# A change to a kernel

A Trainium2 kernel in raw Bass. Each change is traced through the code before it is run; then its result is given, and at the end why.

## The inputs

From the reference program:

~~~python
D_MODEL = 1024
BATCH = 1
SEQ = 256
DEPTH = 2
N_A_LAYERS = DEPTH // 2
N_B_LAYERS = DEPTH - N_A_LAYERS
QB = 128
DA_HEAD_DIM = 64
DA_HEADS = D_MODEL // (2 * DA_HEAD_DIM)
DA_QK = DA_HEADS * 2 * DA_HEAD_DIM
DA_V = DA_HEADS * 2 * DA_HEAD_DIM
DA_IN = 2 * DA_QK + DA_V + DA_V
LAMBDA_INIT = tuple(0.8 - 0.6 * math.exp(-0.3 * l) for l in range(N_A_LAYERS))
SB_HEAD_DIM = 64
SB_HEADS = D_MODEL // SB_HEAD_DIM
SB_W = SB_HEADS * SB_HEAD_DIM
SB_IN = SB_W + SB_W
ROPE_THETA = 500000.0
ROT_DIM = DA_HEAD_DIM // 4
RMS_EPS = 1e-6
N_AB_LAYERS = (DEPTH + 1) // 2
N_C_LAYERS = DEPTH // 2
M_HEADS = 4
M_QK_DIM = 64
M_V_DIM = 128
M_CHUNK = 64
GATE_SOFTCAP = 15.0
G_HEADS = 4
G_K_DIM = 128
G_V_DIM = 128
G_CHUNK = 64
SHORT_CONV = 4
C_HEADS = 8
C_K_DIM = D_MODEL // C_HEADS
C_V_DIM = D_MODEL // C_HEADS
C_CHUNK = 32
D_FF = 2816
FFN_CONV = 3
EPS = 1e-6
M_QK = M_HEADS * M_QK_DIM
M_V = M_HEADS * M_V_DIM
G_QK = G_HEADS * G_K_DIM
G_V = G_HEADS * G_V_DIM
def setup_inputs(seed=0):
    out = dict(first_inputs(seed))
    for name, value in second_inputs(seed + 1).items():
        if name != "x":
            out[name + "_2"] = value
    return out
def setup_inputs(seed=0):
    import zlib
    import numpy as np
    out = dict(_drawn_inputs(seed))
    spreads = {}
    factors = {'a_q_norm': 3.567,
     'a_k_norm': 3.083,
     'a_lk2': 8.0,
     'a_subln': 2.781,
     'kv_norm': 4.094,
     'b_norm': 3.904,
     'norm_gains_2': 3.275,
     'ab_m_norm_2': 8.0,
     'ab_g_a_log_2': 8.0,
     'ab_g_dt_bias_2': 3.098,
     'ab_g_norm_2': 8.0,
     'c_lb_logits_2': 8.0,
     'c_norm_2': 8.0,
     'ffn_conv_b_2': 8.0}
    for name, (base, spread) in spreads.items():
        noise = np.random.default_rng([zlib.crc32(name.encode()), seed]).standard_normal(out[name].shape)
        drawn = base * np.exp(spread * noise) if base else spread * noise
        out[name] = __import__('jax').numpy.asarray(drawn.astype(out[name].dtype))
    for name, factor in factors.items():
        out[name] = (out[name] * factor).astype(out[name].dtype)
    return out
~~~

## The kernel

This version passes the check below. Parts that the changes do not touch are left out, as marked.

~~~python
import itertools
import math
import numpy as np
import concourse.bass as bass
from concourse import mybir
F32 = mybir.dt.float32
F32R = mybir.dt.float32r
I32 = mybir.dt.int32
ALU = mybir.AluOpType
ACT = mybir.ActivationFunctionType
AX = mybir.AxisListType
P = 128
D = 1024
S = 256
ST = S // P
KT = D // P
NC = 512
# ... lines 18 to 25 left out
LEVELS = [1, 2, 4, 8, 16, 32, 64]
NEG = -1.0e30
NEAR, FAR = 32, 5
HB = 64
PK = 2
PIECE = PK * NC
# ... lines 32 to 36 left out
    at = 0
# ... lines 38 to 49 left out
def _const():
    at = 0
    for name, n in [("ident", P), ("causal_neg", P), ("cos", ST * ROT // 2), ("sin", ST * ROT // 2), ("upper", P),
                    ("after", P), ("sb_neg", P), ("neg_ones", P), ("ones", P), ("sb_mask", 3 * P), ("sb_bias", 3 * P),
                    ("levels", HB * (len(LEVELS) - 1)), ("ident64", HB), ("select", 4 * P), ("near", 16 * FAR), ("near_ident", NEAR)]:
# ... lines 55 to 59 left out
def constant_table():
# ... lines 61 to 63 left out
        at, n = CONST[name]
# ... lines 65 to 76 left out
    rb, cb = r % HB, np.arange(HB)[None, :]
# ... lines 78 to 95 left out
    at = 0
# ... lines 97 to 100 left out
N_PAR = _par()
FFN_LAG = 2
def small_parameters(a):
    cols, par = np.zeros((P, 6 * P), np.float32), np.zeros((P, N_PAR), np.float32)
    def put(name, value):
        v = value.reshape(-1, P)
        cols[:, ROW[name]:ROW[name] + v.shape[0]] = v.T
# ... lines 108 to 137 left out
    return cols, par, np.ascontiguousarray(gates.reshape(KT, P, 16).transpose(1, 0, 2).reshape(P, -1))
A_OUT = [(0, 0), (0, 1), (1, 0), (1, 1), (0, 2), (0, 3), (1, 2), (1, 3)]
def weight_pieces(a):
    pieces = []
    def quarter(w, col, i):
        pieces.append(w[i * PK * P:(i + 1) * PK * P, col:col + NC].reshape(PK, P, NC).transpose(1, 0, 2))
    def chunks(w, first, n):
        for c in range(n):
            for i in range(4):
                quarter(w, first + c * NC, i)
    def out(w):
        for c, i in A_OUT:
            quarter(w, c * NC, i)
# ... lines 151 to 161 left out
    for c in (0, 2, 1, 3, 4, 5, 6, 7):
        chunks(wa, c * NC, 1)
# ... lines 164 to 169 left out
    for c in (1, 0, 2):
        chunks(wab, AB_GQKV + c * NC, 1)
# ... lines 172 to 186 left out
class Engine:
    def __init__(self, nc, queue, name):
        self.queue, self.done, self.value = queue, nc.alloc_semaphore(f"{name}_done"), {}
# ... lines 190 to 192 left out
    def mark(self, *step):
        self.count += 1
        if step:
            self.value[step] = self.count
        return 1
    def also(self, *step):
        self.value[step] = self.count
    def wait_ge(self, other, *step):
        value = other.value.get(step, 1)
        if self.met.get(other.done.name, 0) < value:
            self.met[other.done.name] = value
            self.q.wait_ge(other.done, value)
def build(nc, a, out):
# ... lines 206 to 232 left out
    cols = sb("cols", 6 * P)
# ... lines 234 to 237 left out
    psum = nc.alloc_psum_tensor("psum", [P, 8, NC], F32)
    def c_(name, lo=0, hi=None):
        at, n = CONST[name]
        return const[:, at + lo:at + (n if hi is None else hi)]
    def col(name, j=0):
        k = ROW[name]
        return cols[:, k + j:k + j + 1]
# ... lines 245 to 265 left out
    def blk(j):
        return slice((j % 2) * P, (j % 2 + 1) * P)
# ... lines 268 to 284 left out
    def dve_lo():
# ... lines 286 to 290 left out
        dve.q.tensor_tensor(w_lo[i % SPLIT][:, :], raw[i % RAW][:, :], w_hi[i % SPLIT][:, :].bitcast(F32),
                            ALU.subtract).then_inc(dve.done, dve.mark("lo", i))
# ... lines 293 to 297 left out
    def mm(o, lhs, rhs, start=True, stop=True, loose=False):
        kw = {"skip_group_check": True} if loose else {}
        return pe.q.matmul(o, lhs, rhs, start=start, stop=stop, **kw)
# ... lines 301 to 313 left out
    def pe_quarter(name, c, i, kind, src_t, u, pair, free=(), free1=()):
        banks = [2 * pair, 2 * pair + 1]
        n, s = pe_take()
        hi, lo = (view(w[s], 0, PK, NC) for w in (w_hi, w_lo))
# ... lines 318 to 321 left out
        for b in range(2):
# ... lines 323 to 325 left out
            for kk in range(PK):
# ... lines 327 to 330 left out
                else:
                    for f in (2 * b, 2 * b + 1):
                        fs = slice(f * P, (f + 1) * P)
# ... lines 334 to 339 left out
        if i == KT // PK - 1:
            pe.also("half1", name, c)
# ... lines 342 to 344 left out
    def act_token_half(name, c, dst, pair, norm=None):
# ... lines 346 to 350 left out
        act.q.activation(dst[:, 0], psum[:, 2 * pair, :], ACT.Copy, scale=scale).then_inc(
            act.done, act.mark("ev", name, c))
    def dve_token_half(name, c, dst, pair, norm=None):
        dve.wait_ge(pe, "half1", name, c)
        if norm:
            dve.wait_ge(act, "rstd", norm, 1)
            dve.q.tensor_scalar(dst[:, 1], psum[:, 2 * pair + 1, :], norm_rstd[norm][1], None, ALU.mult).then_inc(
                dve.done, dve.mark("ev", name, c))
        else:
            dve.q.tensor_copy(dst[:, 1], psum[:, 2 * pair + 1, :]).then_inc(dve.done, dve.mark("ev", name, c))
    def act_feature_half(name, c, dst, pair, scale=1.0):
        act.wait_ge(pe, "half0", name, c)
        act.q.activation(dst[:, 0:2, :], psum[:, 2 * pair, :].rearrange("p (f t) -> p f t", f=2), ACT.Copy,
                         scale=scale).then_inc(act.done, act.mark("ev", name, c))
    def dve_feature_half(name, c, dst, pair, scale=1.0):
        dve.wait_ge(pe, "half1", name, c)
        dve.q.tensor_scalar(dst[:, 2:4, :], psum[:, 2 * pair + 1, :].rearrange("p (f t) -> p f t", f=2), scale, None,
# ... lines 368 to 371 left out
    def act_rstd(sums, n, dst, *step, eps=eps1):
        act.wait_ge(pool, "eps")
        act.q.activation(dst, sums, ACT.Ln, scale=1.0 / n, bias=eps).then_inc(act.done, act.mark("ln", *step))
        act.wait_ge(act, "ln", *step)
        act.q.activation(dst, dst, ACT.Exp, scale=-0.5).then_inc(act.done, act.mark("rstd", *step))
# ... lines 377 to 379 left out
        sums, rstd = norm_sums[name], norm_rstd[name]
# ... lines 381 to 407 left out
    def dve_feature_rms(name, c, dst, pair, scale, norm):
        dve.wait_ge(dve, "rms_row", norm)
        for b in range(2):
            dve.wait_ge(pe, f"half{b}", name, c)
            dve.q.scalar_tensor_tensor(dst[:, 2 * b:2 * b + 2, :],
# ... lines 413 to 415 left out
    def pe_feature(name, src, kk, ready, bank=None):
# ... lines 417 to 432 left out
    def dve_feature(name, kk, dsts, bank=None):
        b = 4 + kk if bank is None else bank
        dve.wait_ge(act, "hi", name, kk)
        for (hi, lo), gain in dsts:
            for j in range(2):
                k, x = 2 * kk + j, psum[:, b, j * S:(j + 1) * S]
                if gain:
                    last = dve.q.scalar_tensor_tensor(lo[:, k, :], x, gain(k), hi[:, k, :].bitcast(F32), ALU.mult,
                                                      ALU.subtract)
                else:
                    last = dve.q.tensor_tensor(lo[:, k, :], x, hi[:, k, :].bitcast(F32), ALU.subtract)
# ... lines 444 to 465 left out
    def dve_head_norm(name, dst, o, gates, heads, sq, ready):
        sums, rstd = head_sums[name], head_rstd[name]
        for step in ready:
            dve.wait_ge(*step)
        for t in range(ST):
            dve.q.tensor_tensor(dst[:, t], o[:, t], gates[:, t], ALU.mult).then_inc(dve.done, dve.mark("gated", name, t))
        for t in range(ST):
            dve.wait_ge(act, "square", name, t)
            dve.q.tensor_reduce(sums[:, t, :], sq[:, t], AX.X, ALU.add).then_inc(dve.done, dve.mark("sums", name, t))
        dve.wait_ge(act, "rstd", name)
        for t in range(ST):
            dve.wait_ge(dve, "gated", name, t)
            dve.q.tensor_tensor(dst[:, t], dst[:, t], rstd[:, t, :].unsqueeze(2).broadcast_to([P, heads, P]),
                                ALU.mult).then_inc(dve.done, dve.mark("heads", name, t))
    def dve_add(name, c):
        for t in range(ST):
            dst = x_res[:, t, c * NC:(c + 1) * NC]
            dve.wait_ge(pe, f"half{t}", name, c)
            dve.q.tensor_tensor(dst, psum[:, 2 * c + t, :], dst, ALU.add).then_inc(
# ... lines 485 to 530 left out
    def sp_program():
        sp.q.dma_start(x_res[:, 1, :], a["x"][0, P:2 * P, :]).then_inc(in_x[1], 16)
        sp.q.dma_start(cols[:, 0:8], a["cols"][:, 0:8]).then_inc(in_first, 16)
        for i in range(n_pieces):
# ... lines 535 to 543 left out
            elif i == 8:
                sp.q.dma_start(cols[:, 8:], a["cols"][:, 8:]).then_inc(in_rows, 16)
# ... lines 546 to 553 left out
        sp.q.dma_start(out[0, P:2 * P, NC:D], x_res[:, 1, NC:D]).then_inc(out_written, 16)
# ... lines 555 to 557 left out
    qk_sq = [view(scr, 6 * P + i * 1024, ST, NC) for i in range(2)]
# ... lines 559 to 576 left out
    tile_cols = [slice(0, P), slice(P, 3 * P)]
    A_TURN_BANK = (4, 6, 2, 2)
    def a_chunk(c):
        return proj[:, :, A_COLS[c] * NC:(A_COLS[c] + 1) * NC]
# ... lines 581 to 583 left out
        at = 4 * A_COLS[c]
# ... lines 585 to 635 left out
    def act_a_turned(c):
        act.wait_ge(pe, "A.turned", c)
        act.q.activation(a_feat(c)[:, :, 0:P], b4(A_TURN_BANK[c]), ACT.Copy, scale=qk_col[:, c % 2:c % 2 + 1]).then_inc(
            act.done, act.mark("A.qkT", c))
    def dve_a_turned(c):
        dve.wait_ge(pe, "A.turned", c)
        dve.q.tensor_scalar(a_feat(c)[:, :, P:S], b4(A_TURN_BANK[c] + 1), qk_col[:, c % 2:c % 2 + 1], None,
                            ALU.mult).then_inc(dve.done, dve.mark("A.qkT", c))
    def dve_a_sum(c):
        dve.wait_ge(act, "A.qk_sq", c)
        dve.q.tensor_reduce(qk_sum[:, c], qk_sq[c % 2].rearrange("p t (g d) -> p t g d", d=DA_DIM), AX.X,
                            ALU.add).then_inc(dve.done, dve.mark("A.qk_sum", c))
    def dve_a_rope(c):
# ... lines 649 to 661 left out
        dve.q.tensor_tensor(t1, parts[:, 0], parts[:, 1], ALU.subtract)
        dve.q.tensor_tensor(t2, parts[:, 2], parts[:, 3], ALU.add).then_inc(dve.done, dve.mark("A.rope", c))
    def pe_a_scores(h):
# ... lines 665 to 671 left out
        rows = [slice(64 * c, 64 * c + 64) for c in range(2)]
# ... lines 673 to 691 left out
    def pe_a_values(h):
        z, vh = h % 2, slice(h * P, (h + 1) * P)
# ... lines 694 to 732 left out
    def dve_a_mixed(h):
# ... lines 734 to 743 left out
        for t in range(ST):
            last = dve.q.scalar_tensor_tensor(mixed[z][:, tile_cols[t]], probs[z][:, 1, tile_cols[t]],
                                              ratio[:, z, t:t + 1], probs[z][:, 0, tile_cols[t]], ALU.mult, ALU.add)
# ... lines 747 to 752 left out
    def pair_cols(e):
        return slice(e * S, (e + 1) * S)
# ... lines 755 to 763 left out
    def dve_a_pair_sum(e):
        dve.wait_ge(act, "A.ao_sq", e)
        dve.q.tensor_reduce(ao_sum[:, e], head_sq[e % 2].rearrange("p t (h n) -> p t h n", n=P), AX.X,
                            ALU.add).then_inc(dve.done, dve.mark("A.ao_sum", e))
# ... lines 768 to 903 left out
    def dve_a_lambda():
        dve.wait_ge(act, "A.lam_e")
        dve.q.tensor_tensor(neg_lam, lam_e[:, 1:2], lam_e[:, 0:1], ALU.subtract).then_inc(
            dve.done, dve.mark("A.neg_lam"))
        dve.wait_ge(dve, "A.neg_lam")
        dve.q.tensor_scalar(neg_lam, neg_lam, LAMBDA_INIT, None, ALU.subtract).then_inc(dve.done, dve.mark("A.lam"))
    def dve_a_parameters():
        dve.q.wait_ge(in_gain, 16)
        dve.q.wait_ge(in_first, 32)
        for at in (0, 64):
# ... lines 914 to 923 left out
        dve.q.tensor_reduce(lam_s, lam_p, AX.X, ALU.add).then_inc(dve.done, dve.mark("A.lam_s"))
# ... lines 925 to 1023 left out
    def b_tokens(c):
        return bv_tok[:, :, (c % 2) * NC:(c % 2 + 1) * NC]
    def b_gates(c):
        return b_gate[:, 4 * (c % 2):4 * (c % 2) + 4, :]
    def pe_b_quarter(n):
        if n < 16:
# ... lines 1030 to 1032 left out
            pe.also("B.quarter", n)
# ... lines 1034 to 1047 left out
    def pe_b_scores(hp):
# ... lines 1049 to 1051 left out
        rows = [slice(64 * c, 64 * c + 64) for c in range(2)]
# ... lines 1053 to 1064 left out
    def pe_b_value(hp):
        i, bank = hp % 2, 2 + hp % 2
# ... lines 1067 to 1071 left out
        heads = [(c, slice(64 * c, 64 * c + 64), slice((2 * hp + c) * 64, (2 * hp + c) * 64 + 64)) for c in range(2)]
# ... lines 1073 to 1078 left out
    def yb_tiles(kk):
        return slice(2 * kk, 2 * kk + 2)
# ... lines 1081 to 1085 left out
    def dve_yb(kk):
        dve.wait_ge(act, "hi", "yb", kk)
        dve.q.tensor_tensor(u2_t[1][:, yb_tiles(kk), :], by_t[:, yb_tiles(kk), :],
                            u2_t[0][:, yb_tiles(kk), :].bitcast(F32), ALU.subtract).then_inc(
# ... lines 1090 to 1118 left out
    def dve_b_log(hp):
# ... lines 1120 to 1122 left out
        dve.q.scalar_tensor_tensor(stick[hp % 2], sb_z[hp % 2], 0.0, pair_bcast("sb_bias"), ALU.min,
                                   ALU.add).then_inc(dve.done, dve.mark("B.log", hp))
    def dve_b_plus(hp):
# ... lines 1126 to 1129 left out
        dve.q.scalar_tensor_tensor(soft[i], sb_z[i], 0.0, work[i], ALU.max, ALU.add).then_inc(
# ... lines 1131 to 1136 left out
    B_PARTS = (slice(0, 4), slice(4, 6), slice(6, 8))
    def dve_b_gated(part):
        tiles = B_PARTS[part]
# ... lines 1140 to 1148 left out
    lg = cols[:, ROW["lb"]:ROW["lb"] + 16].rearrange("p (l k) -> p l k", l=2)
# ... lines 1150 to 1152 left out
    def dve_lower_bounds():
# ... lines 1154 to 1156 left out
        dve.q.tensor_tensor(lbe, lg, lbm.unsqueeze(1).broadcast_to([P, 2, 8]), ALU.subtract).then_inc(
            dve.done, dve.mark("C.lb0"))
        dve.wait_ge(act, "C.lb")
        dve.q.tensor_tensor(lbs, lbe[:, 0, :], lbe[:, 1, :], ALU.add).then_inc(dve.done, dve.mark("C.lb1"))
# ... lines 1161 to 1166 left out
        dve.q.tensor_tensor(lb, lbe[:, 0, :], lbe[:, 1, :], ALU.add).then_inc(dve.done, dve.mark("C.lb4"))
        dve.wait_ge(dve, "C.lb4")
        dve.q.tensor_tensor(lb, lb, lbe[:, 0, :], ALU.subtract).then_inc(dve.done, dve.mark("C.lb5"))
# ... lines 1170 to 1172 left out
        dve.q.tensor_scalar(q_scale, lb, -1.0, 1.0, ALU.mult, ALU.add).then_inc(dve.done, dve.mark("C.lb7"))
# ... lines 1174 to 1313 left out
    o_gate = view(big, 1032, ST, NC)
    g_gate = view(big, 2056, ST, NC)
# ... lines 1316 to 1324 left out
    gu, gu_f = view(scr, 0, 4, ST, P), view(scr, 0, 2, NC)
# ... lines 1326 to 1328 left out
    at_ = view(scr, 3072, 8, P)
    at_near, at_far = view(scr, 4096, 8, HB), view(scr, 4608, 8, HB)
    cm = [view(scr, 5120 + i * 512, 8, HB) for i in range(2)]
    v_new, rhs = view(scr, 4096, ST, 4, P), view(scr, 5120, ST, 4, P)
    xb = view(scr, 6144, 2, 2, 4, HB)
    o_raw = view(scr, 6144, ST, 4, P)
    xt = view(scr, 7168, 8, P)
    yy = view(scr, 8192, 8, HB)
# ... lines 1337 to 1345 left out
    LAST = len(LEVELS) - 1
    K_, Q_, V_, M_ = range(4)
    AB_PAIR = (0, 1, 0, 1, 0, 1, 1)
    def quad(buf, q):
        return buf[:, 4 * q:4 * q + 4, :]
    def b4(b):
        return psum[:, b, :].rearrange("p (j n) -> p j n", n=P)
    def level_mask(i):
        return c_("levels", i * HB, (i + 1) * HB)
    def row_bcast(rows_of, h, dst):
        return mm(dst, c_("select", h * P, (h + 1) * P)[0:4, :], rows_of[0:4, :])
# ... lines 1357 to 1370 left out
    def dve_gate_w():
        dve.wait_ge(act, "AB.gate_w")
        dve.q.tensor_tensor(gate_lo[:, :, :], gate_w[:, :, :], gate_hi[:, :, :].bitcast(F32), ALU.subtract).then_inc(
# ... lines 1374 to 1390 left out
    def dve_gate_tokens():
        dve.wait_ge(pe, "AB.g_tok")
        dve.q.wait_ge(in_gain, 16)
        for t in range(ST):
            dve.wait_ge(act, "rstd", "n00", t)
            last = dve.q.scalar_tensor_tensor(g_tok[:, t, :], psum[:, 5, t * 16:(t + 1) * 16], norm_rstd["n00"][t],
                                              gate_bias, ALU.mult, ALU.add)
# ... lines 1398 to 1413 left out
    def dve_gates():
        dve.wait_ge(act, "AB.b_exp")
        dve.q.tensor_scalar(beta, beta, 1.0, None, ALU.add).then_inc(dve.done, dve.mark("AB.b_one"))
        dve.wait_ge(act, "AB.a_exp")
        dve.q.tensor_scalar(a_s, a_pos, 2.0, None, ALU.add).then_inc(dve.done, dve.mark("AB.a_two"))
# ... lines 1419 to 1428 left out
        for term in (15, 13, 11, 9, 7, 5, 3):
            dve.wait_ge(dve, "AB.series", term + 2)
            dve.q.scalar_tensor_tensor(a_log1, a_log1, 1.0 / term, a_s2, ALU.add, ALU.mult).then_inc(
                dve.done, dve.mark("AB.series", term))
        dve.wait_ge(dve, "AB.series", 3)
        dve.q.scalar_tensor_tensor(a_log1, a_log1, 1.0, a_s, ALU.add, ALU.mult).then_inc(
# ... lines 1435 to 1438 left out
        dve.q.scalar_tensor_tensor(a_log1, g_tok[:, :, 8:12], 0.0, a_log1, ALU.max, ALU.add).then_inc(
# ... lines 1440 to 1450 left out
    def dve_u():
# ... lines 1452 to 1455 left out
        dve.q.scalar_tensor_tensor(a_tok, th[:, :, 0:4], 15.0, u_tok, ALU.mult, ALU.add).then_inc(
# ... lines 1457 to 1471 left out
    def dve_enm():
        dve.wait_ge(pe, "AB.c_tok")
        dve.q.tensor_tensor(enm, u_tok, tok_heads(psum[:, 4, 0:8]), ALU.subtract).then_inc(dve.done, dve.mark("AB.enm"))
# ... lines 1475 to 1484 left out
        tiles, taps, stride, base = CONV[c]
# ... lines 1486 to 1489 left out
    def dve_taps_of(c, fs):
        tiles, taps, stride, base = CONV[c]
        for tap in (2, 1, 0):
            back = 3 - tap
            for f in fs:
# ... lines 1495 to 1498 left out
                dst = cv[:, tiles + f, :]
                dve.q.scalar_tensor_tensor(dst[:, back:], raw_cv[c % 2][:, f, 0:S - back],
                                           col(taps, tap * stride + base + f), dst[:, back:], ALU.mult,
                                           ALU.add).then_inc(dve.done, dve.mark("tap", c, tap, f))
        dve.also("conv", c)
    def act_v_product(n):
        tiles, taps, stride, base = CONV[V_]
# ... lines 1506 to 1508 left out
        else:
            act.wait_ge(pool, "AB.add", 0)
# ... lines 1511 to 1514 left out
    def pool_v_add(n):
        pool.wait_ge(act, "AB.product", n)
        pool.wait_ge(act, "tap3", V_, 3)
        if n:
            pool.wait_ge(pool, "AB.add", n - 1)
        dst = gv[:, :, n + 1:]
        pool.q.tensor_tensor(dst, dst, taps_out[n % 2][:, :, 0:S - n - 1], ALU.add).then_inc(
            pool.done, pool.mark("AB.add", n))
        if n == 2:
            pool.also("conv", V_)
    def act_conv_silu(c):
        tiles = CONV[c][0]
# ... lines 1527 to 1540 left out
        last.then_inc(pe.done, pe.mark("AB.ss", c))
    def pe_gsum():
        pe.wait_ge(pool, "AB.gu")
        pe.wait_ge(dve, "rms_row", "n00")
        for i in range(2):
            last = mm(psum[:, 6 + i, :], c_("after"), gu_f[:, i, :])
        last.then_inc(pe.done, pe.mark("AB.gsum"))
    def pe_eg():
        pe.wait_ge(dve, "AB.gate")
        mm(psum[:, 5, 0:4], c_("upper"), gate[:, 1, :]).then_inc(pe.done, pe.mark("AB.eg"))
    def act_eg():
        act.wait_ge(pe, "AB.eg")
        act.q.activation(eg, psum[:, 5, 0:4], ACT.Exp).then_inc(act.done, act.mark("AB.eg"))
    def act_rk():
        act.wait_ge(pe, "AB.ss", K_)
        act.wait_ge(pool, "eps")
        act.q.activation(ln_rk, tok_heads(psum[:, 5, 8:16]), ACT.Ln, bias=eps1).then_inc(act.done, act.mark("AB.ln_ss"))
        act.wait_ge(act, "AB.ln_ss")
        act.q.activation(ln_rk, ln_rk, ACT.Copy, scale=-0.5).then_inc(act.done, act.mark("AB.ln_rk"))
        act.wait_ge(act, "AB.ln_rk")
        act.q.activation(rk, ln_rk, ACT.Exp).then_inc(act.done, act.mark("AB.rk"))
    def act_dg():
        act.wait_ge(pe, "AB.gsum")
        act.wait_ge(act, "AB.ln_rk")
        for h in range(4):
            for t in range(ST):
                last = act.q.activation(dg[:, 2 * h + t, :], psum[:, 6 + h // 2, (h % 2) * S + t * P:][:, 0:P], ACT.Exp,
                                        bias=ln_rk[:, t, h:h + 1])
            if h % 2:
                last.then_inc(act.done, act.mark("AB.dg", h // 2))
    def dve_b_rk():
        dve.wait_ge(act, "AB.rk")
        dve.wait_ge(dve, "AB.beta")
        dve.q.tensor_tensor(b_rk, beta, rk, ALU.mult).then_inc(dve.done, dve.mark("AB.b_rk"))
        dve.wait_ge(act, "AB.eg")
        dve.wait_ge(dve, "AB.b_rk")
        dve.q.tensor_tensor(b_eg, b_rk[:, 1, :], eg, ALU.mult).then_inc(dve.done, dve.mark("AB.b_eg"))
    def pe_b_rows():
        pe.wait_ge(dve, "AB.b_rk")
        pe.wait_ge(dve, "AB.enm")
        for t in range(ST):
            last = tr(psum[0:4, 4, t * P:(t + 1) * P], b_rk[:, t, :])
        last.then_inc(pe.done, pe.mark("AB.b_rows"))
    def dve_b_rows():
        dve.wait_ge(pe, "AB.b_rows")
        dve.q.tensor_copy(b_row[0:4, :], psum[0:4, 4, 0:S]).then_inc(dve.done, dve.mark("AB.b_row"))
    def pe_b_bcast():
        pe.wait_ge(dve, "AB.b_row")
        for q in range(2):
            pe.wait_ge(act, "AB.dg", q)
            for h in (2 * q, 2 * q + 1):
                last = row_bcast(b_row, h, psum[:, 6 + q, (h % 2) * S:(h % 2 + 1) * S])
            last.then_inc(pe.done, pe.mark("AB.b_bcast", q))
    def pe_kk():
        pe.wait_ge(act, "cv", K_)
        pe.wait_ge(act, "AB.rk")
        pe.wait_ge(act, "AB.eg")
        pe.wait_ge(dve, "AB.b_row")
        for j in range(8):
            last = mm(psum[:, 4 + j // 4, (j % 4) * P:(j % 4 + 1) * P], gk[:, j // 2, blk(j)], gk[:, j // 2, blk(j)])
            if j % 4 == 3:
                last.then_inc(pe.done, pe.mark("AB.kk", j // 4))
    def dve_at():
        for q in range(2):
            dve.wait_ge(act, "AB.dg", q)
            dve.wait_ge(pe, "AB.b_bcast", q)
            dve.q.tensor_tensor(quad(at_, q), quad(dg, q), b4(6 + q), ALU.mult).then_inc(
# ... lines 1608 to 1616 stand in the diff
        for q in range(2):
            pe.wait_ge(dve, "AB.at0", q)
            for j in range(4 * q, 4 * q + 4):
                last = mm(psum[:, 6 + q, (j % 4) * P:(j % 4 + 1) * P], gk[:, j // 2, blk(j)], gq[:, j // 2, blk(j)])
            last.then_inc(pe.done, pe.mark("AB.kq", q))
    def pe_k_t():
        pe.wait_ge(dve, "AB.at", 1)
        for h in range(4):
            last = tr(psum[:, 5, h * P:(h + 1) * P], gk[:, h, 0:P])
        last.then_inc(pe.done, pe.mark("AB.k_t"))
    def dve_attn():
        for q in range(2):
            dve.wait_ge(pe, "AB.kq", q)
            dve.q.tensor_tensor(quad(attn, q), quad(dg, q), b4(6 + q), ALU.mult).then_inc(
                dve.done, dve.mark("AB.attn", q))
    def dve_kd():
        dve.wait_ge(pe, "AB.k_t")
        for h in range(4):
            last = dve.q.tensor_scalar(kd[:, h, :], psum[:, 5, h * P:(h + 1) * P], dg[:, 2 * h, P - 1:P], None, ALU.mult)
        last.then_inc(dve.done, dve.mark("AB.kd"))
    def dve_eps_q():
        dve.wait_ge(pe, "AB.ss", Q_)
# ... lines 1639 to 1644 stand in the diff
        return xb[:, q, 1, j, :]
    def h4(b, half=0):
        return psum[:, b, 4 * HB * half:4 * HB * (half + 1)].rearrange("p (j n) -> p j n", n=HB)
    def pe_cm_t():
        pe.wait_ge(pool, "AB.cm", 0)
        for q in range(2):
            pe.wait_ge(dve, *(("AB.kd",) if q else ("AB.eps_q",)))
            for j in range(4):
                for g in halves:
                    last = mm(h4(4 + q)[g, j, :], cm[0][g, 4 * q + j, :], ident[g, g])
            last.then_inc(pe.done, pe.mark("AB.cm_t", q))
    def dve_level0():
        id64 = c_("ident64").unsqueeze(1).broadcast_to([P, 4, HB])
        for q in range(2):
# ... lines 1659 to 1678 stand in the diff
            act.wait_ge(pe, "AB.cx", i, q)
            act.q.activation(quad(yy, q)[g], h4(4 + q)[g], ACT.Copy).then_inc(act.done, act.mark("AB.yy", i, q))
    def pe_xy(i):
        for q in range(2):
# ... lines 1683 to 1698 stand in the diff
            dst = xb[:, q].rearrange("p x j n -> p (x j n)")
            dve.q.tensor_tensor(dst, dst, psum[:, 6 + q, :], ALU.subtract).then_inc(dve.done, dve.mark("AB.xx", i, q))
    def act_xt():
        for q in range(2):
            act.wait_ge(dve, "AB.xx", LAST - 1, q)
        for g in halves:
            last = act.q.activation(xt.rearrange("p (q j) n -> p q j n", q=2)[g, :, :, g], xb[g, :, 1], ACT.Copy)
        last.then_inc(act.done, act.mark("AB.xt"))
    def dve_xt():
        for q in range(2):
            dve.wait_ge(pe, "AB.xy", LAST, q)
            dve.q.tensor_scalar(quad(xt, q)[0:HB, :, HB:P], h4(4 + q)[0:HB], -1.0, None, ALU.mult).then_inc(
                dve.done, dve.mark("AB.xt", q))
    def pool_xt():
        pool.wait_ge(pool, "AB.cm", 5)
        pool.q.memset(xt[HB:P, :, 0:HB], 0.0).then_inc(pool.done, pool.mark("AB.xt0"))
    def pool_cm(i):
        if i == 0:
            for q in range(2):
                pool.wait_ge(dve, "AB.at", q)
        elif i == 2:
            pool.wait_ge(dve, "AB.xx", 0, 1)
            pool.wait_ge(pe, "AB.cm_t", 1)
        elif i > 2:
            pool.wait_ge(pe, "AB.cx", i - 2, 1)
        pool.q.tensor_tensor(cm[i % 2], at_near, level_mask(i).unsqueeze(1).broadcast_to([P, 8, HB]), ALU.mult).then_inc(
            pool.done, pool.mark("AB.cm", i))
    def pe_cb():
        for step in ab_evicted(4):
            pe.wait_ge(*step)
        for h in range(4):
            last = row_bcast(c_row, h, psum[:, h // 2, (h % 2) * S:(h % 2 + 1) * S])
        last.then_inc(pe.done, pe.mark("AB.cb"))
    def dve_dm():
        dve.wait_ge(pe, "AB.cb")
        for c in (2, 3):
            dve.wait_ge(dve, "ev", "AB", c)
        dve.wait_ge(dve, "conv", M_)
        dve.wait_ge(act, "tap3", M_, 3)
        dve.wait_ge(act, "AB.product", 2)
        for h in range(M_HEADS):
            cb = psum[:, h // 2, (h % 2) * S:(h % 2 + 1) * S]
            dve.q.tensor_scalar(dm[:, h, 0:S], cb, a_tok[:, 0, h:h + 1], 0.0, ALU.subtract, ALU.max)
            last = dve.q.tensor_scalar(dm[:, h, S:384], cb[:, P:S], a_tok[:, 1, h:h + 1], 0.0, ALU.subtract, ALU.max)
        last.then_inc(dve.done, dve.mark("AB.dm"))
    def act_dm():
        act.wait_ge(dve, "AB.dm")
        act.q.activation(dm, dm, ACT.Exp, scale=-1.0).then_inc(act.done, act.mark("AB.dm"))
    def dve_dm_causal():
        diag = dm.rearrange("p h (j n) -> p h j n", n=P)[:, :, 0:3:2, :]
        dve.wait_ge(act, "AB.dm")
        dve.q.tensor_tensor(diag, diag, c_("upper").unsqueeze(1).unsqueeze(1).broadcast_to([P, 4, 2, P]),
                            ALU.mult).then_inc(dve.done, dve.mark("AB.dm_causal"))
    def pe_m_scores(e):
        pe.wait_ge(act, "cv", M_)
        pe.wait_ge(dve, *(("AB.hm", 0) if e else ("AB.dm",)))
        heads = [(h, slice(64 * (h % 2), 64 * (h % 2) + 64), psum[:, h % 2, 0:384]) for h in (2 * e, 2 * e + 1)]
        for h, r, sc in heads:
            mm(sc[:, 0:S], cv[r, 2 + h // 2, 0:P], cv[r, h // 2, :])
        for h, r, sc in heads:
            mm(sc[:, S:384], cv[r, 2 + h // 2, P:S], cv[r, h // 2, P:S]).then_inc(pe.done, pe.mark("AB.sc", h))
    def dve_m_scores(e):
        dve.wait_ge(dve, "AB.dm_causal")
        for h in (2 * e, 2 * e + 1):
            dve.wait_ge(pe, "AB.sc", h)
            dve.q.scalar_tensor_tensor(dm[:, h, :], psum[:, h % 2, 0:384], 64 ** -0.5, dm[:, h, :], ALU.mult,
                                       ALU.mult).then_inc(dve.done, dve.mark("AB.st", h))
    def pe_m_values(e):
        pe.wait_ge(pool, "AB.v1")
        for h in (2 * e, 2 * e + 1):
            pe.wait_ge(dve, "AB.st", h)
            o = psum[:, h % 2, 0:2 * (P + 1)]
            mm(o[:, 0:P + 1], dm[:, h, 0:P], v1[:, 0, h, :])
            mm(o[:, P + 1:], dm[:, h, P:S], v1[:, 0, h, :], True, False)
            mm(o[:, P + 1:], dm[:, h, S:384], v1[:, 1, h, :], False, True).then_inc(pe.done, pe.mark("AB.mo", h))
    def dve_m_out(e):
        hs = slice(2 * e, 2 * e + 2)
# ... lines 1776 to 1784 left out
            dve.done, dve.mark("AB.den_max", e))
        dve.wait_ge(dve, "AB.den_max", e)
        dve.q.reciprocal(den[:, :, hs], den[:, :, hs]).then_inc(dve.done, dve.mark("AB.den_inv", e))
        dve.wait_ge(dve, "AB.den_inv", e)
        for t in range(ST):
            last = dve.q.tensor_tensor(hm[:, t, hs], o[:, t, :, 0:P],
                                       den[:, t, hs].unsqueeze(2).broadcast_to([P, 2, P]), ALU.mult)
        last.then_inc(dve.done, dve.mark("AB.hm", e))
    def act_m_square():
        act.wait_ge(dve, "AB.hm", 1)
        act.q.activation(m_sq, hm, ACT.Square).then_inc(act.done, act.mark("square", "M"))
    def dve_m_gated():
        dve.wait_ge(act, "ev", "AB", 5)
        dve.wait_ge(dve, "AB.hm", 1)
        dve.wait_ge(pool, "conv", V_)
        dve.q.scalar_tensor_tensor(by_head(ym[:, :, 0:NC]), by_head(o_gate), 1.0, hm, ALU.add, ALU.mult).then_inc(
            dve.done, dve.mark("gated", "M"))
    def dve_m_sums():
        dve.wait_ge(act, "square", "M")
        dve.q.tensor_reduce(head_sums["M"], m_sq, AX.X, ALU.add).then_inc(dve.done, dve.mark("sums", "M"))
    def act_m_rstd():
        act.wait_ge(dve, "sums", "M")
        act_rstd(head_sums["M"], P / 4, head_rstd["M"], "M", eps=eps4)
    def dve_m_heads():
        dve.wait_ge(act, "rstd", "M")
        dve.wait_ge(dve, "gated", "M")
        y = by_head(ym[:, :, 0:NC])
        dve.q.tensor_tensor(y, y, head_rstd["M"].unsqueeze(3).broadcast_to([P, ST, 4, P]), ALU.mult).then_inc(
            dve.done, dve.mark("heads", "M"))
    def act_g_square(t):
        act.wait_ge(*((dve, "AB.o", 1) if t else (act, "AB.o", 0)))
        act.q.activation(g_sq[:, t], o_raw[:, t], ACT.Square).then_inc(act.done, act.mark("square", "G", t))
    def dve_g_gated(t):
        dve.wait_ge(act, "ev", "AB", 6)
        dve.wait_ge(*((dve, "AB.o", 1) if t else (act, "AB.o", 0)))
        dve.q.tensor_tensor(by_head(ym[:, :, NC:])[:, t], o_raw[:, t], by_head(g_gate)[:, t], ALU.mult).then_inc(
            dve.done, dve.mark("gated", "G", t))
    def dve_g_sums(t):
        sums = head_sums["G"][:, t, :]
        dve.wait_ge(act, "square", "G", t)
        dve.q.tensor_reduce(sums, g_sq[:, t], AX.X, ALU.add).then_inc(dve.done, dve.mark("sum", "G", t))
        dve.wait_ge(dve, "sum", "G", t)
        dve.wait_ge(dve, "AB.eps_q")
        dve.q.scalar_tensor_tensor(sums, sums, 1.0 / P, eps_q[:, t, :], ALU.mult, ALU.add).then_inc(
            dve.done, dve.mark("sums", "G", t))
    def act_g_rstd(t):
        rstd = head_rstd["G"][:, t, :]
        act.wait_ge(dve, "sums", "G", t)
        act.q.activation(rstd, head_sums["G"][:, t, :], ACT.Ln).then_inc(act.done, act.mark("ln", "G", t))
        act.wait_ge(act, "ln", "G", t)
        act.q.activation(rstd, rstd, ACT.Exp, scale=-0.5).then_inc(act.done, act.mark("rstd", "G", t))
    def dve_g_heads(t):
        dve.wait_ge(act, "rstd", "G", t)
        dve.wait_ge(dve, "gated", "G", t)
        y = by_head(ym[:, :, NC:])[:, t]
        dve.q.tensor_tensor(y, y, over_heads(head_rstd["G"][:, t, :]), ALU.mult).then_inc(
            dve.done, dve.mark("heads", "G", t))
    YAB_BANK = (0, 1, 5, 6)
    def pe_yab(kk):
        if kk < 2:
            ready = [(dve, "heads", "M"), (dve, "AB.hm", 1)]
        else:
            ready = [(dve, "heads", "G", 0), (dve, "heads", "G", 1), (dve, "AB.ks"), (act, "AB.n", 1)]
        pe_feature("yab", ym, kk, ready, YAB_BANK[kk])
    def act_yab(kk):
        act_feature("yab", kk, [(u2_t, gain_of("m_norm"))], bank=YAB_BANK[kk])
    def dve_yab(kk):
        dve_feature("yab", kk, [(u2_t, gain_of("m_norm"))], YAB_BANK[kk])
    def pe_v_t():
        pe.wait_ge(act, "cv", V_)
        for t in range(ST):
            pe.wait_ge(dve, "AB.xx", LAST - 1, t)
            for h in range(4):
                last = tr(psum[:, 6 + t, h * P:(h + 1) * P], gv[:, h, t * P:(t + 1) * P])
            last.then_inc(pe.done, pe.mark("AB.v_t", t))
    def dve_v_t():
        dve.wait_ge(dve, "AB.beta")
        dve.wait_ge(pe, "AB.cx", 5, 1)
        for t in range(ST):
            dve.wait_ge(pe, "AB.v_t", t)
            dve.q.tensor_tensor(rhs[:, t], b4(6 + t), over_heads(beta[:, t, :]), ALU.mult).then_inc(
                dve.done, dve.mark("AB.v_beta", t))
    def pe_n0():
        pe.wait_ge(dve, "AB.v_beta", 0)
        for q in range(2):
            pe.wait_ge(dve, "AB.xt", q)
            pe.wait_ge(act, "AB.xt")
            pe.wait_ge(pool, "AB.xt0")
            for h in (2 * q, 2 * q + 1):
                last = mm(psum[:, 6, h * P:(h + 1) * P], xt[:, 2 * h, :], rhs[:, 0, h, :])
        last.then_inc(pe.done, pe.mark("AB.n", 0))
    def act_n(t):
        act.wait_ge(pe, "AB.n", t)
        act.wait_ge(pe, "AB.cx", LAST, 1)
        act.q.activation(v_new[:, t], b4(6), ACT.Copy).then_inc(act.done, act.mark("AB.n", t))
    def pe_state():
        pe.wait_ge(act, "AB.n", 0)
        pe.wait_ge(dve, "AB.v_beta", 1)
        for h in range(4):
            last = mm(psum[:, 7, h * P:(h + 1) * P], kd[:, h, :], v_new[:, 0, h, :])
        last.then_inc(pe.done, pe.mark("AB.state"))
        pe.wait_ge(pool, "AB.attn")
        for h in range(4):
            last = mm(psum[:, 4, h * P:(h + 1) * P], attn[:, 2 * h, :], v_new[:, 0, h, :])
        last.then_inc(pe.done, pe.mark("AB.o", 0))
    def act_state():
        act.wait_ge(pe, "AB.state")
        act.q.activation(state, b4(7), ACT.Copy).then_inc(act.done, act.mark("AB.state"))
    def act_o0():
        act.wait_ge(pe, "AB.o", 0)
        act.q.activation(o_raw[:, 0], b4(4), ACT.Copy).then_inc(act.done, act.mark("AB.o", 0))
    def pe_ks():
        pe.wait_ge(act, "AB.state")
        for h in range(4):
            last = mm(psum[:, 5, h * P:(h + 1) * P], gk[:, h, P:S], state[:, h, :])
        last.then_inc(pe.done, pe.mark("AB.ks"))
    def dve_ks():
        dve.wait_ge(pe, "AB.ks")
        dve.wait_ge(dve, "AB.b_eg")
        tmp = rhs[:, 0]
        dve.wait_ge(pe, "AB.n", 0)
        dve.q.tensor_tensor(tmp, b4(5), over_heads(b_eg), ALU.mult).then_inc(dve.done, dve.mark("AB.ks"))
        dve.wait_ge(dve, "AB.ks")
        dve.q.tensor_tensor(rhs[:, 1], rhs[:, 1], tmp, ALU.subtract).then_inc(dve.done, dve.mark("AB.rhs1"))
    def pe_n1():
        pe.wait_ge(dve, "AB.rhs1")
        for h in range(4):
            last = mm(psum[:, 6, h * P:(h + 1) * P], xt[:, 2 * h + 1, :], rhs[:, 1, h, :])
        last.then_inc(pe.done, pe.mark("AB.n", 1))
    def pe_qs():
        for h in range(4):
            last = mm(psum[:, 7, h * P:(h + 1) * P], gq[:, h, P:S], state[:, h, :])
        last.then_inc(pe.done, pe.mark("AB.qs"))
    def dve_qs():
        dve.wait_ge(pe, "AB.qs")
        dve.q.tensor_tensor(o_raw[:, 1], b4(7), over_heads(eg), ALU.mult).then_inc(dve.done, dve.mark("AB.qs"))
    def pe_o1():
        pe.wait_ge(act, "AB.n", 1)
        pe.wait_ge(act, "AB.o", 0)
        for h in range(4):
            last = mm(psum[:, 4, h * P:(h + 1) * P], attn[:, 2 * h + 1, :], v_new[:, 1, h, :])
        last.then_inc(pe.done, pe.mark("AB.o", 1))
    def dve_o1():
        dve.wait_ge(pe, "AB.o", 1)
        dve.wait_ge(dve, "AB.qs")
        dve.q.tensor_tensor(o_raw[:, 1], o_raw[:, 1], b4(4), ALU.add).then_inc(dve.done, dve.mark("AB.o", 1))
# ... lines 1931 to 2016 left out
    def act_ab():
# ... lines 2018 to 2072 left out
        act.q.activation(v1[:, 0, :, 0:P], b4(0), ACT.Copy, scale=norm_rstd["n00"][0]).then_inc(
# ... lines 2074 to 2126 left out
    def dve_ab():
# ... lines 2128 to 2179 left out
        dve.q.tensor_scalar(v1[:, 1, :, 0:P], b4(1), norm_rstd["n00"][1], None, ALU.mult).then_inc(
# ... lines 2181 to 2251 left out
    def act_mix_square(l, c, t):
        act.wait_ge(pe, f"half{t}", f"mix{l}", c)
        act.q.activation(normed[:, t, c * NC:(c + 1) * NC], psum[:, 2 * c + t, :], ACT.Square,
                         accum_out=mix_sums[:, c, t:t + 1]).then_inc(act.done, act.mark("mix_sq", l, c, t))
    def dve_mix_gain(l, c, t):
        cs = slice(c * NC, (c + 1) * NC)
# ... lines 2258 to 2291 left out
    def dve_mix_end(l, name):
        for t in range(ST):
# ... lines 2294 to 2297 left out
            dve.q.scalar_tensor_tensor(x_res[:, t, :], mix_gained[:, t, :], post_rstd[name][:, t:t + 1], x_res[:, t, :],
                                       ALU.mult, ALU.add).then_inc(dve.done, dve.mark(name, "x", t))
# ... lines 2300 to 2325 left out
    def pe_up(l, j):
# ... lines 2327 to 2340 left out
        pe.also("up", l, j)
    def act_up(l, j):
        bank = 2 * (j % 2)
# ... lines 2344 to 2347 left out
    def dve_up_sum(l, j):
        bank = 2 * (j % 2)
        dve.wait_ge(act, "up", l, j)
        dve.q.tensor_tensor(up_sum[j % 2], psum[:, bank:bank + 2, S:2 * S], up_sum[j % 2], ALU.add).then_inc(
# ... lines 2352 to 2360 left out
    def dve_taps(l, j):
        dve.wait_ge(act, "tap2", l, j)
        for i, tap in ((0, 1), (1, 1), (0, 0), (1, 0)) if j < FT - 1 else ((0, 1), (0, 0), (1, 1), (1, 0)):
# ... lines 2364 to 2366 left out
            dve.q.scalar_tensor_tensor(conv[j % 2][:, i, back:], up_sum[j % 2][:, i, 0:S - back],
                                       col(f"tap{tap}_{l}", j + i * FT), conv[j % 2][:, i, back:], ALU.mult,
                                       ALU.add).then_inc(dve.done, dve.mark(f"tap{tap}", l, j, i))
        dve.also("conv", l, j)
# ... lines 2371 to 2387 left out
    def dve_hid(l, j):
        dve.wait_ge(act, "hid", l, j)
        dve.q.tensor_tensor(hid[j % 2][1][:, :], prod[j % 2], hid[j % 2][0][:, :].bitcast(F32),
                            ALU.subtract).then_inc(dve.done, dve.mark("hid", l, j))
    def pe_down(l, j):
        n, s = pe_take()
        pe.wait_ge(dve, "hid", l, j)
        for t in range(ST):
            for c in range(2):
                last = mm3(psum[:, 4 + 2 * t + c, :], [v[:, t * P:(t + 1) * P] for v in hid[j % 2]],
                           [w[s][:, c * NC:(c + 1) * NC] for w in (w_hi, w_lo)], j == 0, j == FT - 1)
# ... lines 2399 to 2401 left out
        pe.also("down", l, j)
        if j == FT - 1:
            pe.also("ffn", l, ST - 1, 1)
# ... lines 2405 to 2461 left out
    def act_ffn_square(l, t, c):
        act.wait_ge(pe, "ffn", l, t, c)
        act.q.activation(normed[:, t, c * NC:(c + 1) * NC], ffn_out[:, t, c * NC:(c + 1) * NC], ACT.Square,
# ... lines 2465 to 2475 left out
    def dve_ffn_gain(l, t, c):
        cs = slice(c * NC, (c + 1) * NC)
# ... lines 2478 to 2480 left out
    def dve_ffn_sum(l, t):
        for c in range(2):
            dve.wait_ge(act, "square", f"f{l}", t, c)
        dve.q.tensor_tensor(post_sums[f"f{l}"][:, t:t + 1], ffn_sums[:, 0, t:t + 1], ffn_sums[:, 1, t:t + 1],
                            ALU.add).then_inc(dve.done, dve.mark("post_sum", f"f{l}", t))
    def dve_ffn_add(l, t):
        dve.wait_ge(act, "rstd", f"f{l}", t)
        for c in range(2):
            cs = slice(c * NC, (c + 1) * NC)
            dve.wait_ge(dve, "times_gain", f"f{l}", t, c)
            dve.q.scalar_tensor_tensor(x_res[:, t, cs], ffn_gained[:, t, cs], post_rstd[f"f{l}"][:, t:t + 1],
                                       x_res[:, t, cs], ALU.mult, ALU.add).then_inc(
# ... lines 2493 to 2513 left out
        at = 8192 if n == 4 else at + 4096 // n
# ... lines 2515 to 2517 left out
    near_att = normed[:, 0, NC:D].rearrange("p (j n) -> p j n", n=NEAR)
    c_sq = [view(scr, 4096 + g * 1024, ST, 4, P) for g in range(2)]
    GB = 1024
    def heads_of(g):
        return slice(4 * g, 4 * g + 4)
    def group_cols(g):
        return slice(g * NC, (g + 1) * NC)
# ... lines 2525 to 2551 left out
    def dve_c_gate(g):
        dve.wait_ge(dve, "C.k", g)
        for h in range(4 * g, 4 * g + 4):
            last = dve.q.scalar_tensor_tensor(fe[:, h, :], ck[:, h, :], lb[:, h:h + 1], rc[:, h, :], ALU.mult, ALU.add)
# ... lines 2556 to 2571 left out
    def pool_c_whole(g):
        pool.wait_ge(dve, "C.gate", g)
        for n in LEVELS[1:]:
# ... lines 2575 to 2577 left out
            halves = whole[n // 2][:, 2 * at:2 * (at + size)].rearrange("p (b two) -> p b two", two=2)
            pool.q.tensor_tensor(whole[n][:, at:at + size], halves[:, :, 0], halves[:, :, 1], ALU.mult).then_inc(
# ... lines 2580 to 2645 left out
    def dve_c_right(i, g):
# ... lines 2647 to 2651 left out
        dst = c_pair(qd, n, g, 1)
        dve.q.tensor_tensor(dst, dst, c_whole(n, g, 0), ALU.mult).then_inc(dve.done, dve.mark("C.right", i, g))
    def dve_c_left(i, g):
# ... lines 2655 to 2657 left out
        dst = c_pair(kd_f, n, g, 0)
        dve.q.tensor_tensor(dst, dst, c_whole(n, g, 1), ALU.mult).then_inc(dve.done, dve.mark("C.left", i, g))
    def dve_c_kept(i, g):
# ... lines 2661 to 2666 left out
        dst = group_near(g).rearrange("p j (b two n) -> p j b two n", two=2, n=n)[:, :, :, 1, :]
        mask = c_("near", 16 * i, 16 * (i + 1)).rearrange("p (b n) -> p b n", n=n)
        src = psum[:, c_bank(i, g), 0:128].rearrange("p (j b n) -> p j b n", j=8, n=n)
        dve.q.copy_predicated(dst, mask.bitcast(I32).unsqueeze(1).broadcast_to([P, 8, 16 // n, n]), src).then_inc(
            dve.done, dve.mark("C.kept", i, g))
    def act_c_near(g):
        act.wait_ge(dve, "C.kept", FAR - 1, g)
        act.wait_ge(pool, "C.att0")
        for lo in range(0, P, NEAR):
            block = slice(lo, lo + NEAR)
            last = act.q.activation(group_att(g)[block, :, block], group_near(g)[block], ACT.Copy)
        last.then_inc(act.done, act.mark("C.near", g))
    def act_c_kept(i, g):
# ... lines 2680 to 2683 left out
        for b in range(P // (2 * n)):
            rows_in_block = slice(2 * n * b, 2 * n * b + n)
# ... lines 2686 to 2688 left out
    def act_c_att1(g):
        act.wait_ge(pe, "C.level", len(LEVELS), g)
        act.q.activation(att1[:, heads_of(g), :], b4(c_bank(len(LEVELS), g)), ACT.Copy).then_inc(
            act.done, act.mark("C.att1", g))
    def pe_c_out(g):
        pe.wait_ge(act, "C.near", g)
        pe.wait_ge(act, "C.kept", LAST, g)
        for step in c_evicted(4 + g):
            pe.wait_ge(*step)
        for t in range(ST):
            if t == 1:
                pe.wait_ge(act, "C.att1", g)
            for h in range(4 * g, 4 * g + 4):
                o, vh = psum[:, 4 + 2 * g + t, (h % 4) * P:(h % 4 + 1) * P], slice(h * P, (h + 1) * P)
# ... lines 2703 to 2708 left out
    def act_c_square(g):
        for t in range(ST):
            act.wait_ge(pe, "C.o", g, t)
            act.q.activation(c_sq[g][:, t], b4(4 + 2 * g + t), ACT.Square).then_inc(act.done, act.mark("C.sq", g, t))
    def dve_c_sums(g):
        dve.wait_ge(act, "C.sq", g, 1)
        dve.q.tensor_reduce(head_sums["C"][:, :, heads_of(g)], c_sq[g], AX.X, ALU.add).then_inc(
# ... lines 2716 to 2719 left out
    def dve_c_heads(g):
        dve.wait_ge(act, "rstd", "C", g)
        for t in range(ST):
            last = dve.q.tensor_tensor(by_head(normed[:, :, :])[:, t, heads_of(g), :], b4(4 + 2 * g + t),
# ... lines 2724 to 2773 left out
    def act_c():
# ... lines 2775 to 2777 left out
        for s in range(32):
# ... lines 2779 to 2793 left out
            if s in (20, 25):
                act_c_kept(LAST, s // 25)
# ... lines 2796 to 2898 left out
    def act_program():
# ... lines 2900 to 2907 left out
        act.q.dma_start(out[0, P:2 * P, 0:NC], x_res[:, 1, 0:NC]).then_inc(out_written, 16)
# ... lines 2909 to 2929 left out
    for engine in (pe, act, dve, pool, sp):
        engine.begin(engine.queue)
    all_programs()
def kernel(**inputs):
# ... lines 2934 to 2936 left out
    cols, par, gate_w = small_parameters(inputs)
    arrays = {"in_x": inputs["x"], "in_norm_gains_2": inputs["norm_gains_2"], "in_pieces": weight_pieces(inputs),
              "in_table": constant_table(), "in_cols": cols, "in_par": par, "in_gate_w": gate_w}
# ... lines 2940 to 2946 left out
~~~

## The check

Each version is built for the chip and then run in the instruction-level simulator with its race detector on. The run must end, and the outputs must be finite and agree with the reference within bounds. A version can fail by a data race, a semaphore race, a deadlock, NaN or inf, wrong values, a read of memory that it has not written, or a refusal by the build. The simulator fills memory that was never written with NaN and refuses most reads of bytes that still belong to an earlier tile.

## Change 1, to the kernel above

~~~diff
--- before.py
+++ after.py
@@ -1608,9 +1608,10 @@
                 dve.done, dve.mark("AB.at0", q))
             dve.wait_ge(pe, "AB.kk", q)
             dve.wait_ge(dve, "AB.at0", q)
-            for dst, r, cols in ((at_near, slice(0, HB), slice(0, HB)), (at_near, slice(HB, P), slice(HB, P)),
-                                 (at_far, slice(0, HB), slice(HB, P))):
-                last = dve.q.tensor_tensor(quad(dst, q)[r], quad(at_, q)[r, :, cols], b4(4 + q)[r, :, cols], ALU.mult)
+            for dst, g, cols in ((at_near, 0, 0), (at_near, 1, 1), (at_far, 0, 1)):
+                r, cols = halves[g], halves[cols]
+                last = dve.q.tensor_tensor(quad(dst, q)[halves[side(q, g)]], quad(at_, q)[r, :, cols],
+                                           b4(4 + q)[r, :, cols], ALU.mult)
             last.then_inc(dve.done, dve.mark("AB.at", q))
     def pe_kq():
         pe.wait_ge(act, "cv", Q_)
@@ -1639,6 +1640,8 @@
         dve.q.tensor_scalar(eps_q, tok_heads(psum[:, 4, 8:16]), EPS, P * EPS, ALU.add, ALU.mult).then_inc(
             dve.done, dve.mark("AB.eps_q"))
     halves = (slice(0, HB), slice(HB, P))
+    def side(q, g):
+        return 1 - g if q else g
     def x_(q, j):
         return xb[:, q, 0, j, :]
     def xt_(q, j):
@@ -1659,20 +1662,30 @@
             dve.wait_ge(pe, "AB.cm_t", q)
             dve.q.scalar_tensor_tensor(xb[:, q, 0], h4(4 + q), -1.0, id64, ALU.mult, ALU.add)
             dve.wait_ge(pool, "AB.cm", 0)
-            dve.q.scalar_tensor_tensor(xb[:, q, 1], quad(cm[0], q), -1.0, id64, ALU.mult, ALU.add).then_inc(
-                dve.done, dve.mark("AB.xx", 0, q))
+            if q == 0:
+                last = dve.q.scalar_tensor_tensor(xb[:, q, 1], quad(cm[0], q), -1.0, id64, ALU.mult, ALU.add)
+            else:
+                for g in range(2):
+                    r = halves[side(q, g)]
+                    last = dve.q.scalar_tensor_tensor(xb[halves[g], q, 1], quad(cm[0], q)[r], -1.0, id64[r], ALU.mult,
+                                                      ALU.add)
+            last.then_inc(dve.done, dve.mark("AB.xx", 0, q))
     def pe_cx(i):
         if i < LAST:
             pe.wait_ge(pool, "AB.cm", i)
         for q in range(2):
             pe.wait_ge(dve, "AB.xx", i - 1, q)
-            for j in range(4):
-                if i < LAST:
-                    for g in halves:
-                        last = mm(h4(4 + q)[g, j, :], cm[i % 2][g, 4 * q + j, :], x_(q, j)[g])
-                else:
-                    last = mm(h4(4 + q)[HB:P, j, :], at_far[0:HB, 4 * q + j, :], x_(q, j)[0:HB])
-            last.then_inc(pe.done, pe.mark("AB.cx", i, q))
+        for j in range(4):
+            for g in range(2) if i < LAST else (1,):
+                for q in range(2):
+                    if i < LAST:
+                        r = halves[side(q, g)]
+                        last = mm(h4(4 + q)[halves[g], j, :], cm[i % 2][r, 4 * q + j, :], x_(q, j)[r])
+                    else:
+                        r = halves[side(q, 0)]
+                        last = mm(h4(4 + q)[HB:P, j, :], at_far[r, 4 * q + j, :], x_(q, j)[r])
+        last.then_inc(pe.done, pe.mark("AB.cx", i, 1))
+        pe.also("AB.cx", i, 0)
     def act_yy(i):
         g = slice(0, P) if i < LAST else halves[1]
         for q in range(2):
@@ -1683,16 +1696,23 @@
             pe.wait_ge(act, "AB.yy", i, q)
             if i < LAST:
                 pe.wait_ge(dve, "AB.attn", q)
-                for j in range(4):
-                    for g in halves:
-                        mm(h4(6 + q, 0)[g, j, :], xt_(q, j)[g], yy[g, 4 * q + j, :])
-                for j in range(4):
-                    for g in halves:
-                        last = mm(h4(6 + q, 1)[g, j, :], yy[g, 4 * q + j, :], xt_(q, j)[g])
-            else:
-                for j in range(4):
+        if i < LAST:
+            for j in range(4):
+                for g in range(2):
+                    r = halves[g]
+                    for q in range(2):
+                        mm(h4(6 + q, 0)[halves[side(q, g)], j, :], xt_(q, j)[r], yy[r, 4 * q + j, :])
+            for j in range(4):
+                for g in range(2):
+                    r = halves[g]
+                    for q in range(2):
+                        last = mm(h4(6 + q, 1)[r, j, :], yy[r, 4 * q + j, :], xt_(q, j)[r])
+        else:
+            for j in range(4):
+                for q in range(2):
                     last = mm(h4(4 + q)[0:HB, j, :], yy[HB:P, 4 * q + j, :], xt_(q, j)[HB:P])
-            last.then_inc(pe.done, pe.mark("AB.xy", i, q))
+        last.then_inc(pe.done, pe.mark("AB.xy", i, 1))
+        pe.also("AB.xy", i, 0)
     def dve_xx(i):
         for q in range(2):
             dve.wait_ge(pe, "AB.xy", i, q)
~~~

### Trace

1. Hunks in the diff's order.
 - `dve_at`: the outputs for q=1 go to the opposite 64-partition half of `at_near` and `at_far`. Inputs are still `at_` and bank 4+q.
 - New helper `side(q, g)`: g for q=0, 1-g for q=1.
 - `dve_level0`: for q=1 the `xb[:, 1, 1]` write is split into two half writes from the opposite half of `cm[0]`.
 - `pe_cx`: all waits come first, the loops run j, g, q, operands come from `side`, and there is one mark plus `also`. Banks 4 and 5.
 - `pe_xy`: the same reordering, banks 6 and 7 (4 and 5 at LAST). The first product's output half follows `side`. One mark plus `also`.

2. `dve_at`, q=0: `at_near` rows 0:64 take block 0, rows 64:128 take block 1, and `at_far` rows 0:64 take the cross block, as before. For q=1, `(at_near,0,0)` has r=0:64 and writes rows 64:128; `(at_near,1,1)` reads 64:128 and writes 0:64; `(at_far,0,1)` reads rows 0:64, columns 64:128, and writes rows 64:128. Both halves of `at_near` are written before `AB.at` 1, which `pool_cm(0)` awaits through `pool.wait_ge(dve, "AB.at", q)`. Each instruction has one SBUF input and one PSUM input, both starting at r; only the output start moves. The Trainium skill's hold model treats output quadrants apart from input quadrants; a differing output start is an accepted form. `halves` and `side` are bound below this function in the same enclosing scope, before `all_programs()` calls it.

3. Does the Pool mask still fit swapped blocks? `level_mask(i)` covers 128 partitions by 64 columns. The visible constant line has `rb, cb = r % HB, ...`, so row masks repeat modulo 64. This supports the swap, although the full assignment of the levels table is left out. Thus `cm` for q=1 holds block 1-g in half g.

4. `pe_cm_t` is unchanged: half g in, half g out. For q=1, bank 5 half g gets the transpose of block 1-g. The first level0 instruction therefore makes `x_` swapped. The new code writes `xb[halves[g], 1, 1]` from `cm[0]` at `halves[1-g]`, which is block g, so `xt_` is unswapped. `id64[r]` starts where `cm` starts, so the two SBUF inputs share a quadrant. The mark sits on the second half write, and `pool_cm(2)` awaits `AB.xx` 0,1, so `cm[0]` is not overwritten early.

5. `pe_cx(1)`, q=1, g=0: r=64:128, `cm` and `x_` both hold block 0 there, output is bank 5 rows 0:64. For g=1: r=0:64, block 1, output rows 64:128. So `yy` is unswapped. Trips i=2 to 5 repeat this. At i=6 = LAST, q=0 uses `at_far` rows 0:64; q=1 uses r = `halves[side(1,0)]` = 64:128, where step 2 put the cross block and where swapped X holds block 0. Output rows 64:128 match `act_yy`, which takes `halves[1]`.

6. `pe_xy(1)`, q=1, g=0: X^T and Y of block 0 at rows 0:64, product to bank 7 rows 64:128, which is where `x_` holds block 0. The second product goes to rows 0:64, matching `xt_`. `dve_xx` subtracts the whole 128 by 512 bank from `xb[:, q]`: columns 0:256 swapped, 256:512 unswapped, consistent in both. LAST reads `xt_` rows 64:128, block 1 unswapped, and Y there; output rows 0:64 match `dve_xt`. `act_xt` copies only `xb[g, :, 1]`, unswapped, so it needs no change.

7. Semaphores. `pe.mark("AB.cx", i, 1)` adds one and `also("AB.cx", i, 0)` records the same count. `act_yy`, `act_n`, `pool_cm` and `dve_v_t` look up those names and now wait for the final matmul. The Trainium skill states that matmuls complete in program order, so one increment covers all. PE now needs both `AB.xx` values before either q: both come from `dve_level0` or `dve_xx(i-1)`, which need only earlier PE work. For `pe_xy`, `act_yy(i)` needs only `pe_cx(i)`, already issued. `dve_attn` produces both q together from `pe_kq`. No cycle is visible in these functions; their full placement in the programs is left out.

8. Reuse of memory. `cx(i)` rewrites bank 4+q after PE waited for `AB.yy`, i-1, q, in `pe_xy(i-1)`; `xy(i)` rewrites bank 6+q after `AB.xx`, i-1, q, in `pe_cx(i)`. `v_new` overlays `at_far` at 4608..5119, including the newly used rows 64:128; `act_n` awaits `AB.cx` LAST,1, now the last reader. `rhs` overlays `cm`, guarded by `AB.cx` 5,1. The earlier tenant of `at_far` rows 64:128 is not visible.

9. Do row tiles of PE meet in one bank? In `pe_cx`, bank 4 rows 0:64 always come from row tile 0 and bank 5 rows 0:64 from row tile 64, so no bank and quadrant sees two row tiles within a trip. At LAST the earlier tiles lie behind the `AB.xx` waits. In `pe_xy`, however, the first loop writes bank 7 rows 0:64 from SBUF rows 64:128 (g=1), and the second writes bank 7 rows 0:64 from SBUF rows 0:64 (g=0). The closing order is j=3, g=1, q=1 into bank 7, then j=0, g=0, q=0 into bank 6, then j=0, g=0, q=1 into bank 7. No wait separates the two bank 7 writes.

10. The Trainium skill says that TensorE writes from different row tiles into one bank and quadrant can raise a collision when they overlap, even at different columns. Here the bytes differ (columns 0:256 against 256:512), one matmul lies between, and matmuls start and complete in order. The hazard is therefore possible on silicon. Whether the simulator's detector, which sees two disjoint byte ranges written by one in-order engine, reports it is not settled by the printed lines. The old pattern already had two row tiles in one bank, but in different quadrants, so it does not settle this.

11. Accumulation flags: each `mm` has start and stop true, so clearing a bank's written bits in a quadrant destroys no open sum; data of finished products stays.

12. Forecast: values, waits and reuse agree throughout the index tracing. The riskiest new access is the bank 7 write across the two `pe_xy` loops. Consumption is closed by `last.then_inc(pe.done, pe.mark("AB.xy", i, 1))`, while the row-tile overlap remains a possible bank conflict rather than a certain one. A pass is more likely than a reported conflict.

Verdict before the run: it passes the check (chance of passing: 70 in 100).

### Result

The version failed with a data race.

~~~text
PsumBankConflict: PSUM bank conflict (core 0): PE WRITE(psum) and the earlier PE WRITE(psum) both use PSUM bank 7, partitions 0-31, and nothing orders them: the earlier instruction is PE instruction #2050 and engine PE is only synchronized with PE instructions through #2010. PSUM collision: two Tensor Engine matmuls from different row tiles (stationary operands at SBUF partitions 64 and 0, tiling mode 64x64) write the same PSUM bank quadrant (partitions 0-63 and 0-63) without ordering. The PE array runs different row tiles of one tiling mode concurrently; on trn2 this is NRT error 1004 (PSUM_COLLISION) at 4 or more fp32 columns per matmul and silently wrong sums at 1-2 columns.
Prior Instruction I-2292 :  PE Matmult out=[dt.float32@psum_set+3776:[[4096, 64], [1, 64]]] in=[dt.float32@scr_set+860608:[[13312, 64], [1, 64]], dt.float32@scr_set+859072:[[13312, 64], [1, 64]]] start_tensor_calc=True stop_tensor_calc=True tile_size=(64, 64) tile_position=(64, 0) 
Current Instruction I-2294 :  PE Matmult out=[dt.float32@psum_set+3840:[[4096, 64], [1, 64]]] in=[dt.float32@scr_set+6912:[[13312, 64], [1, 64]], dt.float32@scr_set+8448:[[13312, 64], [1, 64]]] start_tensor_calc=True stop_tensor_calc=True tile_size=(64, 64) tile_position=(0, 0) 
~~~

## Trying a fix

Step 9 names this pair: the second `pe_xy` loop (row tile 0, I-2294) meets the first loop's write (row tile 64, I-2292) in bank 7. Repair: PE waits for the first loop's completion.

~~~diff
--- before.py
+++ after.py
@@ -1702,5 +1702,7 @@
                     r = halves[g]
                     for q in range(2):
-                        mm(h4(6 + q, 0)[halves[side(q, g)], j, :], xt_(q, j)[r], yy[r, 4 * q + j, :])
+                        last = mm(h4(6 + q, 0)[halves[side(q, g)], j, :], xt_(q, j)[r], yy[r, 4 * q + j, :])
+            last.then_inc(pe.done, pe.mark("AB.xy0", i))
+            pe.wait_ge(pe, "AB.xy0", i)
             for j in range(4):
                 for g in range(2):
~~~

The mark sits on the first loop's last matmul, and matmuls complete in order, so the wait closes every pair between the two loops. Later counts shift, but consumers look them up by name. The wait needs only PE work already issued, so it adds no deadlock. Trips, `pe_cm_t` and LAST are separated by `AB.xx` or `AB.yy` waits. The remaining risk is a later fault in swapped values or left-out engine code that this stop hid. Chance of passing: 88 in 100.

The patched version passed the check.

The run confirms that the added wait between the two loops clears the reported conflict and that the outputs agree; the patched version was not run on a chip. The patch cures the fault and keeps the change. It gives up overlap between the loops, for q=0 too: bank 6 has one row tile per half and needed no wait. The same wait covers bank 7 partitions 64-127.

## Why change 1 failed

The rule is in the message and in the Trainium skill's PSUM page: different row tiles may not access one bank and quadrant at the same time, and software must order them. The old loops wrote `[g, j, :]` from half `g` in both products, so each bank half had one row tile.

A chip is exposed too: the page measured error 1004 at 4 or more columns, and these matmuls have 64. Whether this pair overlaps in time on a chip was not tested.

The trace in hindsight. Step 9 found the bank, partitions and pair that the message reports. Step 10 was right to call the hazard possible on silicon, but it went wrong in leaving the detector's view open because of disjoint bytes, one matmul between and in-order completion. It let in-order start and completion count towards ordering.

The tensor engine page says that matmuls on different row tiles run concurrently while completing in order. The PSUM page says that a different address in the same bank and quadrant still collides. With no wait between the two loops, those rules point to a reported conflict. Step 12 repeated the error: it said that the waits agree, though none stood between the two loops, and it held a pass to be more likely than a reported conflict.

Step 9 was also incomplete. Bank 7 partitions 64-127 take row tile 0 in the first loop (g=0) and row tile 64 in the second (g=1), likewise unordered.

To carry over. When a change moves matmul operands or outputs to other partitions, or drops a wait between matmuls, list the stationary start partition for every write to each PSUM bank quadrant. Two different row tiles of one tiling mode there need a wait that orders them, on PE itself or through another engine, or an explicit drain; disjoint columns and in-order completion do not supply that order.
